# A change to a kernel

A Trainium2 kernel in Tile for eight cores. Each change is traced through the code before it is run; then its result is given, and at the end why.

## The inputs

From the reference program:

~~~python
D_MODEL = 1024
BATCH = 1
SEQ = 256
DEPTH = 2
GRID_W = 64
CTX_LEN = 256
N_MIXERS = 2
N_ATTN_LAYERS = (DEPTH + 1) // 2
N_POOL_LAYERS = DEPTH // 2
N_MOD = 6
N_HEADS = 8
HEAD_DIM = 64
V_DIM = 2 * HEAD_DIM
ROPE_THETA = 10000.0
Q_BLOCK = 128
POOL_WINDOWS = (2, 4, 8, 16)
N_POOL_GROUPS = 4
POOL_GROUP_DIM = D_MODEL // N_POOL_GROUPS
N_EXPERTS = 32
N_EXPERT_GROUPS = 4
EXPERTS_PER_GROUP = N_EXPERTS // N_EXPERT_GROUPS
TOP_K = 2
D_EXPERT = D_MODEL // 2
MOE_BLOCK = 256
NORM_EPS = 1e-6
kernel_name = 'hybrid_diffattn_pool_moe_dit'
_drawn_inputs = setup_float32
def setup_float32(seed: int = 0) -> dict:
    key = jax.random.key(0)
    ks = jax.random.split(key, 26)
    f32 = jnp.float32
    D = D_MODEL
    G = POOL_GROUP_DIM
    def nrm(k, shape, scale):
        return jax.random.normal(k, shape, f32) * scale
    return {
        'x': nrm(ks[0], (BATCH, SEQ, D), 1.0),
        'c': nrm(ks[1], (BATCH, D), 1.0),
        'ctx': nrm(ks[2], (BATCH, CTX_LEN, D), 1.0),
        'c_ctx': nrm(ks[3], (D,), 1.0),
        'ada_w': nrm(ks[4], (DEPTH, D, N_MOD * D), 0.5 * D ** -0.5),
        'ada_b': nrm(ks[5], (DEPTH, N_MOD * D), 0.01),
        'norm1_g': 1.0 + nrm(ks[6], (DEPTH, D), 0.05),
        'norm2_g': 1.0 + nrm(ks[7], (DEPTH, D), 0.05),
        'attn_w_in': nrm(ks[8], (N_ATTN_LAYERS, D, 3 * D), D ** -0.5),
        'attn_w_out': nrm(ks[9], (N_ATTN_LAYERS, N_HEADS * V_DIM, D), (N_HEADS * V_DIM) ** -0.5),
        'attn_q_gain': 1.0 + nrm(ks[10], (N_ATTN_LAYERS, HEAD_DIM), 0.05),
        'attn_k_gain': 1.0 + nrm(ks[11], (N_ATTN_LAYERS, HEAD_DIM), 0.05),
        'attn_lq1': nrm(ks[12], (N_ATTN_LAYERS, HEAD_DIM), 0.1),
        'attn_lk1': nrm(ks[13], (N_ATTN_LAYERS, HEAD_DIM), 0.1),
        'attn_lq2': nrm(ks[14], (N_ATTN_LAYERS, HEAD_DIM), 0.1),
        'attn_lk2': nrm(ks[15], (N_ATTN_LAYERS, HEAD_DIM), 0.1),
        'attn_sub_gain': 1.0 + nrm(ks[16], (N_ATTN_LAYERS, V_DIM), 0.05),
        'pool_w_in': nrm(ks[17], (N_POOL_LAYERS, D, D), D ** -0.5),
        'pool_w_group': nrm(ks[18], (N_POOL_LAYERS, N_POOL_GROUPS, G, G), G ** -0.5),
        'pool_scale': 1.0 + nrm(ks[19], (N_POOL_LAYERS, D), 0.1),
        'pool_w_out': nrm(ks[20], (N_POOL_LAYERS, D, D), D ** -0.5),
        'router_w': nrm(ks[21], (D, N_EXPERTS), D ** -0.5),
        'router_b': nrm(ks[22], (N_EXPERTS,), 0.01),
        'moe_w_gate': nrm(ks[23], (DEPTH, N_EXPERTS, D, D_EXPERT), D ** -0.5),
        'moe_w_up': nrm(ks[24], (DEPTH, N_EXPERTS, D, D_EXPERT), D ** -0.5),
        'moe_w_down': nrm(ks[25], (DEPTH, N_EXPERTS, D_EXPERT, D), D_EXPERT ** -0.5),
    }
def setup_float32(seed=0):
    import zlib
    import numpy as np
    out = dict(_drawn_inputs(seed))
    spreads = {}
    factors = {'attn_q_gain': 5.665, 'attn_lq2': 8.0, 'router_b': 3.139}
    for name, (base, spread) in spreads.items():
        noise = np.random.default_rng([zlib.crc32(name.encode()), seed]).standard_normal(out[name].shape)
        drawn = base * np.exp(spread * noise) if base else spread * noise
        out[name] = jnp.asarray(drawn.astype(out[name].dtype))
    for name, factor in factors.items():
        out[name] = (out[name] * factor).astype(out[name].dtype)
    return out
def setup_inputs():
    return {k: jnp.asarray(v).astype(jnp.bfloat16) for k, v in setup_float32(0).items()}
~~~

## The kernel

This version passes the check below. Parts that the changes do not touch are left out, as marked.

~~~python
import numpy as np
import concourse.bass as bass
import concourse.tile as tile
from concourse import mybir
BF = mybir.dt.bfloat16
F32 = mybir.dt.float32
F16 = mybir.dt.float16
I32 = mybir.dt.int32
AF = mybir.ActivationFunctionType
OP = mybir.AluOpType
AX = mybir.AxisListType
ALL = ("core_a", "core_b", "hbm")
GROUPS = [list(range(8))]
EPS = 1e-6
CAP = 64
def input_shard_spec():
    ex = (None, ALL, None, None)
    return {
        "c": (None, ALL),
        "c_ctx": (ALL,),
        "ada_w": (None, ALL, None),
        "attn_w_out": (None, None, ALL),
# ... lines 23 to 30 left out
def _tables():
    L = 256
    row = np.repeat(np.arange(4, dtype=np.float32), 64)
    col = np.tile(np.arange(64, dtype=np.float32), 4)
# ... lines 35 to 37 left out
    cos = np.tile(np.cos(ang).T, (2, 1))
    sin = np.tile(np.sin(ang).T, (2, 1))
# ... lines 40 to 46 left out
    ident = np.eye(128, dtype=np.float32)
    upper = np.triu(np.ones((128, 128), np.float32), 1)
    ones = np.ones((128, 128), np.float32)
# ... lines 50 to 52 left out
    iota = np.tile(np.arange(1, CAP + 1, dtype=np.float32), (128, 1))
# ... lines 54 to 67 left out
def kernel(tc, ins, outs):
    nc = tc.nc
    V, S, G, T, SP = nc.vector, nc.scalar, nc.gpsimd, nc.tensor, nc.sync
# ... lines 71 to 76 left out
    with contextlib.ExitStack() as st:
        P = st.enter_context(tc.sbuf_pool(name="persist", bufs=1))
        WP = st.enter_context(tc.sbuf_pool(name="weights", bufs=12))
        SC = st.enter_context(tc.sbuf_pool(name="scratch", bufs=4))
        SB = st.enter_context(tc.sbuf_pool(name="work", bufs=1))
        PS = st.enter_context(tc.psum_pool(name="psum", bufs=8))
        def ps(shape, dt=F32, name="ps"):
            return PS.tile(shape, dt, name=name, tag="ps")
        cnt = [0]
        def sb(shape, dt=F32, name=None):
            cnt[0] += 1
            return P.tile(shape, dt, name=f"{name or 't'}_{cnt[0]}")
        def wtile(shape, dt, name):
            return SC.tile(shape, dt, name=name, tag="s8")
# ... lines 91 to 98 left out
        bufs = [ev1, ev1b, evs] + evl + evb
        cc = st.enter_context(tc.collective(replica_groups=GROUPS, shared_outs=[t[:] for t in bufs], sems=16))
        st.enter_context(tc.manual_schedule(engines={mybir.EngineType.PE, mybir.EngineType.DVE, mybir.EngineType.Activation, mybir.EngineType.Pool, mybir.EngineType.SP}))
        semi = [0]
        def xchg(dst, src, **kw):
            sem = cc.sems[semi[0]]
            semi[0] += 1
            inc = cc.remote_dma_broadcast_einops(dst, src, remote_sem=sem, **kw)
            cc.wait_inc(sem, inc, acquire=[dst])
        def half(key, b):
            return ev[key].rearrange("p r f -> p (r f)")[:, b * 1024:(b + 1) * 1024].rearrange("p (r f) -> p r f", r=8)
        AG = dict(repeat="R p f -> S p R f")
        A2A = dict(rearrange="R p S f -> S p R f")
        stream = []
        WINDOW = 3
        def after(d, other):
            tc.add_manual_dep(d.ins, other.ins.name, mybir.DependencyInfo(mybir.DependencyClass.Sync, mybir.DependencyReason.DATA), reason="window")
        def bulk(out, in_):
            d = SP.dma_start(out=out, in_=in_)
            if len(stream) >= WINDOW:
                after(d, stream[-WINDOW])
            stream.append(d)
            return d
        def col(ap):
            return ap.rearrange("(p o) -> p o", o=1)
        def row(ap):
            return ap.rearrange("(o p) -> o p", o=1)
# ... lines 126 to 134 left out
        ada0 = WP.tile([128, 4096], BF, name="ada0", tag="w")
# ... lines 136 to 138 left out
        ident = ids[:, 0:128].bitcast(F16)
# ... lines 140 to 145 left out
        G.dma_start(out=pack[0:96, :], in_=ins["ada_b"].rearrange("i (b p) -> (i b) p", p=128))
        G.dma_start(out=pack[96:112, :], in_=ins["norm1_g"].rearrange("i (b p) -> (i b) p", p=128))
        G.dma_start(out=pack[112:128, :], in_=ins["norm2_g"].rearrange("i (b p) -> (i b) p", p=128))
# ... lines 149 to 153 left out
        onesf = sb([128, 128], F32, "onesf")
# ... lines 155 to 157 left out
        def load_wqkv(i):
            bulk(wqkv[:, :, i * 128:(i + 1) * 128], win[:, :, bass.ds(pid * 128 + i * 1024, 128)])
# ... lines 160 to 165 left out
        ada1 = WP.tile([128, 4096], BF, name="ada1", tag="w")
        ada2 = WP.tile([128, 4096], BF, name="ada2", tag="w")
        ada3 = WP.tile([128, 4096], BF, name="ada3", tag="w")
# ... lines 169 to 184 left out
        def load_experts(L):
            def piece(nm, e, h):
                key = dict(g="moe_w_gate", u="moe_w_up", d="moe_w_down")[nm]
                if (L, nm, e) not in wt:
                    wt[L, nm, e] = WP.tile([128, 4096], BF, name=f"w{nm}{L}{e}", tag="w")
                v = wt[L, nm, e][:].rearrange("p (k f) -> p k f", k=4 if nm == "d" else 8)
                src = ins[key][L, e].rearrange("(k p) f -> p k f", p=128)
                if nm == "d":
                    bulk(v[:, :, h * 512:h * 512 + 512], src[:, :, h * 512:h * 512 + 512])
                else:
                    bulk(v[:, h * 4:h * 4 + 4], src[:, h * 4:h * 4 + 4])
# ... lines 196 to 208 left out
        ones = cst[:, 128:256]
# ... lines 210 to 213 left out
        iota = cst[:, 1024:1024 + CAP]
        SQ = AF.Square
        dummy = sb([128, 1], F32, "dummy")
        def preload(func):
            S.activation(out=dummy[:], in_=eps[:], func=func)
        wz = sb([128, 512], BF, "wz")
        G.memset(wz[:], 0.0)
        def warm(n, w=None):
            p_ = ps([128, 512], name="warm")
            for _ in range(n):
                T.matmul(p_[:], lhsT=wz[:, 0:128] if w is None else w, rhs=wz[:], start=True, stop=True)
        def rsq(dst, ssq, scale=1.0 / 1024):
            S.activation(out=dst, in_=ssq, func=AF.Sqrt, scale=scale, bias=eps[:])
            V.reciprocal(out=dst, in_=dst)
        def hold(i, inst):
            after(stream[i], inst)
        cs = sb([128, 2], F16, "cs")
        S.activation(out=cs[:], in_=cin[:], func=AF.Silu)
# ... lines 232 to 236 left out
        S.copy(out=pay1[:], in_=pm1[:].rearrange("p a b -> p (a b)"))
        xchg(ev1[:], pay1[:], **AG)
        G.dma_start(out=pack3[0:1, :], in_=ins["attn_sub_gain"][0:1, :])
        G.dma_start(out=pack3[1:2, :], in_=row(ins["pool_scale"][0, :]))
# ... lines 241 to 244 left out
        for L in range(2):
# ... lines 246 to 259 left out
        for h in range(2):
            for b in (h * 2, h * 2 + 1):
                if b < 3:
                    junk = SB.tile([128, 1024], BF, name="jk", tag="jk")
                    V.scalar_tensor_tensor(out=junk[:], in0=xt[:, b, :], scalar=1.0, in1=xt[:, b, :], op0=OP.mult, op1=OP.mult, accum_out=ssq[:, b:b + 1])
                else:
                    junk = SB.tile([128, 1024], BF, name="jk2", tag="X")
# ... lines 267 to 270 left out
            for j in range(7):
                for b in (h * 2, h * 2 + 1):
                    T.matmul(pxh[j][:, b * 128:(b + 1) * 128], lhsT=xt[:, b, j * 128:(j + 1) * 128], rhs=dx[:, b, :], start=True, stop=True)
        V.tensor_copy(out=vecs[:], in_=pvec[:, 0:128])
        T.transpose(pvec[:, 128:256], pack2[:], identb)
        mod1 = sb([128, 32], F32, "mod1")
        V.tensor_reduce(out=mod1[:], in_=ev1[:].rearrange("p r f -> p f r"), axis=AX.X, op=OP.add)
        m1 = mod1[:].rearrange("p (m j t) -> p m j t", m=2, j=8)
        V.tensor_tensor(out=m1, in0=m1, in1=vecs[:, 0:16].rearrange("p (m j) -> p m j", m=2).unsqueeze(3).to_broadcast([128, 2, 8, 2]), op=OP.add)
        a1 = sb([128, 8, 2], F32, "a1")
        V.scalar_tensor_tensor(out=a1[:], in0=m1[:, 1], scalar=1.0, in1=vecs[:, 96:104].unsqueeze(2).to_broadcast([128, 8, 2]), op0=OP.add, op1=OP.mult)
        V.tensor_copy(out=colf[:, 0:2], in_=pvec[:, 128:130])
        V.tensor_scalar(out=colf[:, 0:1], in0=colf[:, 0:1], scalar1=0.125, scalar2=None, op0=OP.mult)
        hT = wtile([128, 8, 512], F16, "hT")
        def mod_h(j):
            V.tensor_scalar(out=hT[:, j, 0:256], in0=pxh[j][:, 0:256], scalar1=a1[:, j, 0:1], scalar2=m1[:, 0, j, 0:1], op0=OP.mult, op1=OP.add)
            S.activation(out=hT[:, j, 256:512], in_=pxh[j][:, 256:512], func=AF.Identity, scale=a1[:, j, 1:2], bias=m1[:, 0, j, 1:2])
        mod_h(0)
        pxh[7] = ps([128, 512], name="pxh")
        for b in range(4):
            T.matmul(pxh[7][:, b * 128:(b + 1) * 128], lhsT=xt[:, b, 896:1024], rhs=dx[:, b, :], start=True, stop=True)
        for j in range(1, 8):
            mod_h(j)
        xow = sb([128, 2, 128], BF, "xow")
        V.tensor_copy(out=xow[:], in_=xt[:, 0:2, bass.ds(pid * 128, 128)])
        pk = ps([128, 512], name="pk")
        pq = ps([128, 256], name="pq")
        for j in range(8):
            T.matmul(pk[:], lhsT=wqkv[:, j, 128:256], rhs=hT[:, j, :], start=j == 0, stop=j == 7)
            T.matmul(pq[:], lhsT=wqkv[:, j, 0:128], rhs=hT[:, j, 0:256], start=j == 0, stop=j == 7)
        s1_ = wtile([128, 4096], BF, "s1_")
        sq = s1_[:, 0:768]
        qk = s1_[:, 768:1536].bitcast(F16)
# ... lines 304 to 306 left out
        t2 = s1_[:, 3328:3840].bitcast(F16).rearrange("p (a t) -> p a t", a=2)
        s2_ = wtile([128, 4096], BF, "s2_")
        S.activation(out=sq[:, 256:768], in_=pk[:], func=SQ)
        V.tensor_scalar(out=qk[:, 256:768], in0=pk[:], scalar1=colf[:, 1:2], scalar2=None, op0=OP.mult)
        S.activation(out=sq[:, 0:256], in_=pq[:], func=SQ)
        V.tensor_scalar(out=qk[:, 0:256], in0=pq[:], scalar1=colf[:, 0:1], scalar2=None, op0=OP.mult)
        pv = ps([128, 4, 128], name="pv")
        def v_block(b):
            for j in range(8):
                T.matmul(pv[:, b, :], lhsT=hT[:, j, b * 128:(b + 1) * 128], rhs=wqkv[:, j, 256:384], start=j == 0, stop=j == 7)
        v_block(0)
        prk = ps([128, 6, 2], name="prk")
        for i in range(6):
            o = i * 128 + 256 if i < 4 else (i - 4) * 128
            T.matmul(prk[:, i, :], lhsT=sq[:, o:o + 128], rhs=blkavg[:, 0::64], start=True, stop=True)
        rn = sb([128, 12], F32, "rn")
        S.activation(out=rn[:], in_=prk[:].rearrange("p a b -> p (a b)"), func=AF.Sqrt, bias=eps[:])
        preload(AF.Exp)
        prot = ps([128, 512], name="prot")
        T.matmul(prot[:], lhsT=rot, rhs=qk[:, 0:512], start=True, stop=True)
        rkh = sb([128, 8], F16, "rkh")
        V.reciprocal(out=rn[:], in_=rn[:])
        V.tensor_copy(out=rkh[:], in_=rn[:, 0:8])
        v_block(1)
        pbc = ps([128, 512], name="pbc")
        for kb in range(4):
            for m in range(2):
                T.matmul(pbc[m * 64:m * 64 + 64, kb * 128:(kb + 1) * 128], lhsT=rkh[:, kb * 2 + m:kb * 2 + m + 1].to_broadcast([128, 64]), rhs=ident, start=True, stop=True)
        qk2 = qk[:, 0:512].rearrange("p (a t) -> p a t", a=2)
        G.tensor_tensor(out=t1, in0=qk2, in1=cosT.unsqueeze(1).to_broadcast([128, 2, 256]), op=OP.mult)
        V.tensor_tensor(out=t2, in0=prot[:].rearrange("p (a t) -> p a t", a=2), in1=sinT.unsqueeze(1).to_broadcast([128, 2, 256]), op=OP.mult)
        T.transpose(pvec[:, 256:384], pack3[:], identb)
        plam = ps([128, 2], name="plam")
        lp = sb([128, 2], F32, "lp")
        G.memset(lp[:], 0.0)
        V.tensor_copy(out=colf[:, 2:6], in_=pvec[:, 256:260])
        V.tensor_tensor(out=qf[:, 512:768], in0=pbc[:, 256:512], in1=qk[:, 512:768], op=OP.mult)
        V.tensor_tensor(out=qf[:, 0:512].rearrange("p (a t) -> p a t", a=2), in0=t1, in1=t2, op=OP.add)
        V.tensor_tensor(out=qf[:, 256:512], in0=pbc[:, 0:256], in1=qf[:, 256:512], op=OP.mult)
        V.tensor_scalar(out=colf[:, 2:3], in0=colf[:, 2:3], scalar1=0.8, scalar2=None, op0=OP.mult)
        for m in range(2):
            sl_ = slice(m * 64, m * 64 + 64)
            V.tensor_tensor(out=lp[sl_, m:m + 1], in0=colf[sl_, 4:5], in1=colf[sl_, 5:6], op=OP.mult)
        v_block(2)
        v_block(3)
        S.copy(out=vv, in_=pv[:])
        pr = wtile([128, 4, 512], F16, "pr")
        nmx = sb([128, 4], F32, "nmx")
        sm = sb([128, 4], F32, "sm")
        pss = []
        for qb in range(2):
            for m in range(2):
                p_ = ps([128, 512], name="pS")
                pss.append(p_)
                T.matmul(p_[:], lhsT=qf[m * 64:(m + 1) * 64, qb * 128:(qb + 1) * 128], rhs=qf[m * 64:(m + 1) * 64, 256:768], start=True, stop=True)
        ls = sb([128, 2], F32, "ls")
        nlam = sb([128, 1], F32, "nlam")
        dg = sb([128, 4, 128], F16, "dg")
        def probs(i):
            V.tensor_reduce(out=nmx[:, i:i + 1], in_=pss[i][:], axis=AX.X, op=OP.max, negate=True)
            V.tensor_tensor(out=nmx[:, i:i + 1], in0=nmx[:, i:i + 1], in1=rn[:, 8 + i:9 + i], op=OP.mult)
            S.activation(out=pr[:, i, :], in_=pss[i][:], func=AF.Exp, bias=nmx[:, i:i + 1], scale=rn[:, 8 + i:9 + i], accum_out=sm[:, i:i + 1])
        def diag(i, E):
            if i % 2 == 0:
                E.tensor_scalar(out=dg[:, i, :], in0=ident, scalar1=sm[:, i:i + 1], scalar2=None, op0=OP.mult)
            else:
                E.tensor_scalar(out=dg[:, i, :], in0=ident, scalar1=sm[:, i:i + 1], scalar2=nlam[:, 0:1], op0=OP.mult, op1=OP.mult)
        T.matmul(plam[:], lhsT=onesf[:], rhs=lp[:], start=True, stop=True)
        S.activation(out=ls[:], in_=plam[:], func=AF.Exp)
        probs(0)
        probs(1)
        pmr = ps([128, 80], name="pmr")
        for b in range(80):
            t = ada1 if b < 32 else (ada2 if b < 64 else ada3)
            o = b % 32 if b < 64 else b - 64
            T.matmul(pmr[:, b:b + 1], lhsT=t[:, o * 128:(o + 1) * 128], rhs=cs[:, 0:1], start=True, stop=True)
        V.tensor_tensor(out=nlam[:], in0=ls[:, 1:2], in1=ls[:, 0:1], op=OP.subtract)
        V.tensor_scalar(out=nlam[:], in0=nlam[:], scalar1=-0.2, scalar2=None, op0=OP.add)
        probs(2)
        V.reciprocal(out=sm[:, 0:2], in_=sm[:, 0:2])
# ... lines 387 to 391 left out
        V.tensor_copy(out=pay2[:], in_=pmr[:])
        xchg(ev1b[:], pay2[:], **AG)
        wT = s2_[:, 0:1024].bitcast(F16).rearrange("p (b k q) -> p b k q", b=2, k=4)
        of = s2_[:, 2048:2560].bitcast(F32).rearrange("p (b v) -> p b v", b=2)
# ... lines 396 to 402 left out
        def weights_T(qb):
            for kb in range(4):
                for m in range(2):
                    i = qb * 2 + m
                    T.matmul(pw[qb][:, kb, :], lhsT=pr[:, i, kb * 128:(kb + 1) * 128], rhs=dg[:, i, :], start=m == 0, stop=m == 1)
        def o_block(qb):
            for kb in range(4):
                T.matmul(po_[qb][:], lhsT=wT[:, qb, kb, :], rhs=vv[:, kb, :], start=kb == 0, stop=kb == 3)
        def o_norm(qb):
            S.activation(out=jo[:, qb], in_=po_[qb][:], func=SQ, accum_out=so_[:, qb:qb + 1])
            V.tensor_copy(out=of[:, qb], in_=po_[qb][:])
            rsq(so_[:, qb:qb + 1], so_[:, qb:qb + 1], 1.0 / 128)
            V.tensor_scalar(out=do[:, qb], in0=ident, scalar1=so_[:, qb:qb + 1], scalar2=None, op0=OP.mult)
        weights_T(0)
        for i in (2, 3):
            V.reciprocal(out=sm[:, i:i + 1], in_=sm[:, i:i + 1])
            diag(i, V)
        V.tensor_copy(out=wT[:, 0], in_=pw[0][:])
        weights_T(1)
        o_block(0)
        S.copy(out=wT[:, 1], in_=pw[1][:])
        o_norm(0)
        o_block(1)
        T.matmul(poT[:, 0:128], lhsT=of[:, 0], rhs=do[:, 0], start=True, stop=True)
        o_norm(1)
        T.matmul(poT[:, 128:256], lhsT=of[:, 1], rhs=do[:, 1], start=True, stop=True)
        io = V.tensor_scalar(out=oT[:], in0=poT[:], scalar1=colf[:, 2:3], scalar2=None, op0=OP.mult)
        hold(17, io)
        xchg(ev["e2"], oT[:], **AG)
        modr = sb([128, 80], F32, "modr")
        V.tensor_reduce(out=modr[:], in_=ev1b[:].rearrange("p r f -> p f r"), axis=AX.X, op=OP.add)
        V.tensor_tensor(out=modr[:], in0=modr[:], in1=vecs[:, 16:96], op=OP.add)
        md = modr[:].rearrange("p (m j) -> p m j", j=8)
        own = sb([128, 10], F32, "own")
        V.tensor_copy(out=own[:].unsqueeze(2), in_=md[:, :, bass.ds(pid, 1)])
        IDX = {(0, "g1"): 0, (0, "sh2"): 1, (0, "s2"): 2, (0, "g2"): 3}
        for i, n in enumerate(("sh1", "s1", "g1", "sh2", "s2", "g2")):
            IDX[1, n] = 4 + i
        def own_col(L, n):
            return own[:, IDX[L, n]:IDX[L, n] + 1]
        def own_diag(L, n):
            dd = SB.tile([128, 128], F32, name="dd", tag="dd", bufs=4)
            V.tensor_scalar(out=dd[:], in0=ident, scalar1=own_col(L, n), scalar2=None, op0=OP.mult)
            return dd
        def own_row(dd):
            p_ = ps([128, 128], name="prow")
            T.matmul(p_[:], lhsT=onesf[:], rhs=dd[:], start=True, stop=True)
            o = sb([128, 128], F32, "row")
            S.copy(out=o[:], in_=p_[:])
            return o
        def scale_vec(s_idx, ncol):
            a = sb([128, 8], F32, "a")
            V.scalar_tensor_tensor(out=a[:], in0=md[:, s_idx, :], scalar=1.0, in1=vecs[:, ncol:ncol + 8], op0=OP.add, op1=OP.mult)
            return a
        a2, rwo, rbias, g1r, g2r = {}, {}, {}, {}, {}
        rwown = sb([128, 32], BF, "rwown")
        V.tensor_copy(out=rwown[:].unsqueeze(1), in_=rw[:, bass.ds(pid, 1), :])
        def router_rows(L):
            a2[L] = scale_vec(IDX[L, "s2"], 112 + 8 * L)
            ao = sb([128, 1], F32, "ao")
            V.tensor_copy(out=ao[:], in_=a2[L][:, bass.ds(pid, 1)])
            rwo[L] = sb([128, 32], F32, "rwo")
            V.tensor_scalar(out=rwo[L][:], in0=rwown[:], scalar1=ao[:, 0:1], scalar2=None, op0=OP.mult)
        def router_bias(L):
            prod = SB.tile([128, 8, 32], F32, name="prod", tag="sqx")
            V.tensor_tensor(out=prod[:], in0=rw[:], in1=md[:, IDX[L, "sh2"], :].unsqueeze(2).to_broadcast([128, 8, 32]), op=OP.mult)
            bs = sb([128, 32], F32, "bs")
            V.tensor_reduce(out=bs[:], in_=prod[:].rearrange("p j e -> p e j"), axis=AX.X, op=OP.add)
            V.tensor_tensor(out=bs[0:1, :], in0=bs[0:1, :], in1=rb[:], op=OP.add)
            return bs
        def bias_rows(L, bs):
            pb_ = ps([128, 32], name="pb_")
            T.matmul(pb_[:], lhsT=onesf[:], rhs=bs[:], start=True, stop=True)
            rbias[L] = sb([128, 32], F32, "rbias")
            V.tensor_copy(out=rbias[L][:], in_=pb_[:])
# ... lines 478 to 480 left out
        x0T = SB.tile([128, 256], F32, name="x0T", tag="xT", bufs=2)
        S.copy(out=x0T[:], in_=pxo[:])
        warm(9)
        dd, bs = {}, {}
        dd[0, "g1"] = own_diag(0, "g1")
        router_rows(0)
        bs[0] = router_bias(0)
        dd[0, "g2"] = own_diag(0, "g2")
        router_rows(1)
        bs[1] = router_bias(1)
        dd[1, "g1"] = own_diag(1, "g1")
        dd[1, "g2"] = own_diag(1, "g2")
        def out_proj(L, w, src, xpT, xpt, lkey):
            pT = ps([128, 256], name="pprojT")
            for j in range(8):
                T.matmul(pT[:], lhsT=w[:, j, :], rhs=src[:, j, :], start=j == 0, stop=j == 7)
            pt = ps([128, 2, 128], name="pproj")
            def tok(b):
                for j in range(8):
                    T.matmul(pt[:, b, :], lhsT=src[:, j, b * 128:(b + 1) * 128], rhs=w[:, j, :], start=j == 0, stop=j == 7)
            tok(0)
            if L == 0:
                g1r[0] = own_row(dd[0, "g1"])
            xT = SB.tile([128, 256], F32, name="xT", tag="xT", bufs=2)
            V.scalar_tensor_tensor(out=xT[:], in0=pT[:], scalar=own_col(L, "g1"), in1=xpT[:], op0=OP.mult, op1=OP.add)
            sqx = SB.tile([128, 256], F32, name="sqx", tag="sqx")
            S.activation(out=sqx[:], in_=xT[:], func=SQ)
            pl = ps([128, 2, 33], name="pl")
            for b in range(2):
                T.matmul(pl[:, b, 0:32], lhsT=xT[:, b * 128:(b + 1) * 128], rhs=rwo[L][:], start=True, stop=True)
            for b in range(2):
                T.matmul(pl[:, b, 32:33], lhsT=sqx[:, b * 128:(b + 1) * 128], rhs=onesf[:, 0:1], start=True, stop=True)
            tok(1)
            pay = sb([128, 66], F32, "payl")
            V.tensor_copy(out=pay[:], in_=pl[:].rearrange("p b e -> p (b e)"))
            xchg(evl[L][:], pay[:], **AG)
            xg = SB.tile([128, 2, 128], F32, name="xg", tag="sqx")
            V.tensor_tensor(out=xg[:], in0=pt[:], in1=g1r[L][:].unsqueeze(1).to_broadcast([128, 2, 128]), op=OP.mult)
            xb = sb([128, 2, 128], BF, "xb")
            hold((20, 46)[L], V.tensor_tensor(out=xb[:], in0=xg[:], in1=xpt[:], op=OP.add))
            xchg(ev[lkey], xb[:].rearrange("p b d -> p (b d)"), **AG)
            xtok = SB.tile([128, 2, 128], F32, name="xtok", tag="xtok", bufs=2)
            V.tensor_tensor(out=xtok[:], in0=xg[:], in1=xpt[:], op=OP.add)
            return xT, xtok
        x1T, x1t = out_proj(0, wo, ev["e2"], x0T, xow, "e3")
        bias_rows(0, bs[0])
        bias_rows(1, bs[1])
        warm(4)
        def moe(L, xkey, a2a_key, meanwhile):
            lgs = sb([128, 2, 33], F32, "lgs")
            el = evl[L][:].rearrange("p r (b e) -> p b e r", b=2)
            r2 = sb([128, 2], F32, "r2")
            V.tensor_reduce(out=lgs[:, :, 32:33], in_=el[:, :, 32:33], axis=AX.X, op=OP.add)
            S.activation(out=r2[:], in_=lgs[:, :, 32], func=AF.Sqrt, scale=1.0 / 1024, bias=eps[:])
            preload(AF.Exp)
            V.tensor_reduce(out=lgs[:, :, 0:32], in_=el[:, :, 0:32], axis=AX.X, op=OP.add)
            V.reciprocal(out=r2[:], in_=r2[:])
            lg = sb([128, 2, 32], F32, "lg")
            for b in range(2):
                V.scalar_tensor_tensor(out=lg[:, b, :], in0=lgs[:, b, 0:32], scalar=r2[:, b:b + 1], in1=rbias[L][:], op0=OP.mult, op1=OP.add)
            mx = sb([128, 2], F32, "mx")
            V.tensor_reduce(out=mx[:], in_=lg[:], axis=AX.X, op=OP.max, negate=True)
            pb = sb([128, 2, 32], F32, "pb")
            for b in range(2):
                S.activation(out=pb[:, b, :], in_=lg[:, b, :], func=AF.Exp, bias=mx[:, b:b + 1])
            xn = wtile([128, 2, 1024], F16, "xn")
            xg = ev[xkey].rearrange("p r (b d) -> p b r d", b=2)
            for b in range(2):
                S.activation(out=xn[:, b, :].rearrange("p (r d) -> p r d", r=8), in_=xg[:, b], func=AF.Copy, scale=r2[:, b:b + 1])
            warm(7, xg[:, 0, 0, :])
            top = sb([128, 2, 4, 8], F32, "top")
            for b in range(2):
                for g in range(4):
                    V.max(out=top[:, b, g, :], in_=pb[:, b, g * 8:(g + 1) * 8])
            sc, gv, vv2 = pads[L]
            V.tensor_tensor(out=sc[:, :, 0:4], in0=top[:, :, :, 0], in1=top[:, :, :, 1], op=OP.add)
            V.tensor_reduce(out=gv[:, :, 0:1], in_=sc[:], axis=AX.X, op=OP.max)
            scr = sb([128, 2, 8], F32, "scr")
            for b in range(2):
                V.match_replace(out=scr[:, b, :], in_to_replace=gv[:, b, :], in_values=sc[:, b, :], imm_value=-20.0)
            gm = sb([128, 2, 4], F32, "gm")
            V.tensor_tensor(out=gm[:], in0=scr[:, :, 0:4], in1=sc[:, :, 0:4], op=OP.not_equal)
            pmk = sb([128, 2, 32], F32, "pmk")
            V.tensor_tensor(out=pmk[:].rearrange("p b (g e) -> p (b g) e", g=4), in0=pb[:].rearrange("p b (g e) -> p (b g) e", g=4),
                            in1=gm[:].rearrange("p b g -> p (b g)").unsqueeze(2).to_broadcast([128, 8, 8]), op=OP.mult)
            t8 = sb([128, 2, 8], F32, "t8")
            for b in range(2):
                V.max(out=t8[:, b, :], in_=pmk[:, b, :])
            V.tensor_copy(out=vv2[:, :, 0:2], in_=t8[:, :, 0:2])
            pmr_ = sb([128, 2, 32], F32, "pmr_")
            for b in range(2):
                V.match_replace(out=pmr_[:, b, :], in_to_replace=vv2[:, b, :], in_values=pmk[:, b, :], imm_value=-20.0)
            mine = bass.ds(pid * 4, 4)
            sob = sb([128, 2, 4], F16, "sob")
            V.tensor_tensor(out=sob[:], in0=pmr_[:, :, mine], in1=pmk[:, :, mine], op=OP.not_equal)
            pp = ps([128, 2, 4], name="pp")
            T.matmul(pp[:, 0, :], lhsT=upper, rhs=sob[:, 0, :], start=True, stop=True)
            T.matmul(pp[:, 1, :], lhsT=ones, rhs=sob[:, 0, :], start=True, stop=False)
            T.matmul(pp[:, 1, :], lhsT=upper, rhs=sob[:, 1, :], start=False, stop=True)
            warm(3)
            p1 = sb([128, 2, 4], F16, "p1")
            V.scalar_tensor_tensor(out=p1[:], in0=pp[:], scalar=1.0, in1=sob[:], op0=OP.add, op1=OP.mult)
            Sm = SB.tile([128, 8, CAP], F16, name="Sm", tag="Sm")
            V.tensor_tensor(out=Sm[:], in0=iota.unsqueeze(1).to_broadcast([128, 8, CAP]),
                            in1=p1[:].rearrange("p b e -> p (b e)").unsqueeze(2).to_broadcast([128, 8, CAP]), op=OP.is_equal)
            Sv = Sm[:].rearrange("p (b e) s -> p b (e s)", b=2)
            den = sb([128, 2], F32, "den")
            V.tensor_tensor(out=den[:], in0=t8[:, :, 0], in1=t8[:, :, 1], op=OP.add)
            V.reciprocal(out=den[:], in_=den[:])
            gat = sb([128, 2, 4], F32, "gat")
            V.tensor_tensor(out=gat[:], in0=pmk[:, :, mine], in1=den[:].unsqueeze(2).to_broadcast([128, 2, 4]), op=OP.mult)
            X = SB.tile([128, 8, 4 * CAP], F16, name="X", tag="X")
            for q in range(4):
                pg = ps([128, 2, 4 * CAP], name="pg")
                for jj in range(2):
                    j = q * 2 + jj
                    for b in range(2):
                        T.matmul(pg[:, jj, :], lhsT=xn[:, b, j * 128:(j + 1) * 128], rhs=Sv[:, b, :], start=b == 0, stop=b == 1)
                for jj in range(2):
                    j = q * 2 + jj
                    if jj == 0:
                        V.tensor_scalar(out=X[:, j, :], in0=pg[:, jj, :], scalar1=a2[L][:, j:j + 1], scalar2=md[:, IDX[L, "sh2"], j:j + 1], op0=OP.mult, op1=OP.add)
                    else:
                        S.activation(out=X[:, j, :], in_=pg[:, jj, :], func=AF.Identity, scale=a2[L][:, j:j + 1], bias=md[:, IDX[L, "sh2"], j:j + 1])
            preload(AF.Silu)
            Gm = SB.tile([128, 8, CAP], F16, name="Gm", tag="Gm")
            V.tensor_tensor(out=Gm[:], in0=Sm[:], in1=gat[:].rearrange("p b e -> p (b e)").unsqueeze(2).to_broadcast([128, 8, CAP]), op=OP.mult)
            pgt = ps([128, 2, 256], F16, name="pgt")
            for pr_ in range(2):
                for b in range(2):
                    T.transpose(pgt[:, pr_, b * 128:(b + 1) * 128], Gm[:, b * 4 + pr_ * 2:b * 4 + pr_ * 2 + 2, :].rearrange("p e s -> p (e s)"), ident)
            GT = SB.tile([128, 2, 256], F16, name="GT", tag="GT")
            S.copy(out=GT[:], in_=pgt[:])
            acts = {}
            meanwhile()
            def gate_up(e):
                ph = ps([128, 2, 4, CAP], name="ph")
                for gi, nm in enumerate("gu"):
                    w = wt[L, nm, e][:].rearrange("p (k f) -> p k f", k=8)
                    for f in range(4):
                        for k in range(8):
                            T.matmul(ph[:, gi, f, :], lhsT=w[:, k, f * 128:(f + 1) * 128], rhs=X[:, k, e * CAP:(e + 1) * CAP], start=k == 0, stop=k == 7)
                sl = SB.tile([128, 4, CAP], F32, name="sl", tag="sl", bufs=2)
                S.activation(out=sl[:], in_=ph[:, 0], func=AF.Silu)
                acts[e] = SB.tile([128, 4, CAP], BF, name="ac", tag="ac", bufs=4)
                V.tensor_tensor(out=acts[e][:], in0=sl[:], in1=ph[:, 1], op=OP.mult)
            ys = [SB.tile([128, 1024], BF, name="y", tag="y", bufs=2) for _ in range(2)]
            def down(pr_, hf):
                py = ps([128, 512], name="py")
                for f in range(4):
                    for i in range(2):
                        w = wt[L, "d", pr_ * 2 + i][:].rearrange("p (k f) -> p k f", k=4)
                        T.matmul(py[i * 64:(i + 1) * 64, :], lhsT=acts[pr_ * 2 + i][:, f, :], rhs=w[:, f, hf * 512:(hf + 1) * 512], start=f == 0, stop=f == 3)
                V.tensor_copy(out=ys[pr_][:, hf * 512:hf * 512 + 256], in_=py[:, 0:256])
                S.copy(out=ys[pr_][:, hf * 512 + 256:hf * 512 + 512], in_=py[:, 256:512])
            gate_up(0)
            gate_up(1)
            gate_up(2)
            down(0, 0)
            down(0, 1)
            gate_up(3)
            po = [ps([128, 512], name="po") for _ in range(4)]
            def scatter(pr_, hf):
                for b in range(2):
                    T.matmul(po[hf * 2 + b][:], lhsT=GT[:, pr_, b * 128:(b + 1) * 128], rhs=ys[pr_][:, hf * 512:(hf + 1) * 512], start=pr_ == 0, stop=pr_ == 1)
            scatter(0, 0)
            scatter(0, 1)
            part = wtile([128, 2, 8, 128], BF, "part")
            warm(2)
            down(1, 0)
            warm(2)
            scatter(1, 0)
            warm(2)
            down(1, 1)
            scatter(1, 1)
            for hf in range(2):
                for b in range(2):
                    o = part[:, b, hf * 4:hf * 4 + 4, :]
                    i_ = po[hf * 2 + b][:].rearrange("p (s d) -> p s d", s=4)
                    if b == 0:
                        V.tensor_copy(out=o, in_=i_)
                    else:
                        ip = S.copy(out=o, in_=i_)
            if L == 0:
                hold(38, ip)
                preload(AF.Sqrt)
            for b in range(2):
                xchg(half(a2a_key, b), part[:, b], **A2A)
        def token_sum(key, b, L, xpt, o, res):
            pc = ps([128, 128], name="pc")
            e = half(key, b)
            for r in range(8):
                T.matmul(pc[:], lhsT=identb, rhs=e[:, r, :], start=r == 0, stop=r == 7)
            V.tensor_tensor(out=o[:, b], in0=pc[:], in1=g2r[L][:], op=OP.mult)
            V.tensor_tensor(out=res[:, b], in0=o[:, b], in1=xpt[:, b], op=OP.add)
        shb = sb([128, 8, 128], F16, "shb")
        def meanwhile0():
            g2r[0] = own_row(dd[0, "g2"])
            g1r[1] = own_row(dd[1, "g1"])
            g2r[1] = own_row(dd[1, "g2"])
            S.copy(out=shb[:], in_=md[:, IDX[1, "sh1"], :].unsqueeze(2).to_broadcast([128, 8, 128]))
        moe(0, "e3", "e4", meanwhile0)
        psh = ps([128, 256], name="psh")
        for j in range(8):
            T.matmul(psh[:], lhsT=shb[:, j, :], rhs=pwin[:, j, :], start=j == 0, stop=j == 7)
        a11 = scale_vec(IDX[1, "s1"], 104)
        aw = wtile([128, 8, 256], F16, "aw")
        for j in range(8):
            if j % 3 < 2:
                V.tensor_scalar(out=aw[:, j, :], in0=pwin[:, j, :], scalar1=a11[:, j:j + 1], scalar2=None, op0=OP.mult)
            else:
                S.activation(out=aw[:, j, :], in_=pwin[:, j, :], func=AF.Copy, scale=a11[:, j:j + 1])
        brow = sb([128, 256], F32, "brow")
        S.copy(out=brow[:], in_=psh[:])
        warm(4)
        pcT = ps([128, 256], name="pcT")
        for b in range(2):
            for r in range(8):
                T.matmul(pcT[:, b * 128:(b + 1) * 128], lhsT=half("e4", b)[:, r, :], rhs=identb, start=r == 0, stop=r == 7)
        x2b = sb([128, 256], BF, "x2b")
        V.scalar_tensor_tensor(out=x2b[:], in0=pcT[:], scalar=own_col(0, "g2"), in1=x1T[:], op0=OP.mult, op1=OP.add)
        xchg(ev["e5"], x2b[:], **AG)
        x2T = SB.tile([128, 256], F32, name="x2T", tag="xT", bufs=2)
        V.scalar_tensor_tensor(out=x2T[:], in0=pcT[:], scalar=own_col(0, "g2"), in1=x1T[:], op0=OP.mult, op1=OP.add)
        sq2 = SB.tile([128, 256], F32, name="sqx", tag="sqx")
        S.activation(out=sq2[:], in_=x2T[:], func=SQ)
        ps2 = ps([128, 2], name="ps2")
        for b in range(2):
            T.matmul(ps2[:, b:b + 1], lhsT=sq2[:, b * 128:(b + 1) * 128], rhs=onesf[:, 0:1], start=True, stop=True)
        pays = sb([128, 2], F32, "pays")
        hold(40, S.copy(out=pays[:], in_=ps2[:]))
        xchg(evs[:], pays[:], **AG)
        tsum = SB.tile([128, 2, 128], F32, name="tsum", tag="sqx")
        x2t = SB.tile([128, 2, 128], F32, name="x2t", tag="xtok", bufs=2)
        for b in range(2):
            token_sum("e4", b, 0, x1t, tsum, x2t)
        e5 = ev["e5"]
        warm(2)
        pu = ps([128, 2, 256], name="pu")
        for b in range(2):
            for j in range(8):
                T.matmul(pu[:, b, :], lhsT=e5[:, j, b * 128:(b + 1) * 128], rhs=aw[:, j, :], start=j == 0, stop=j == 7)
        r3 = sb([128, 2], F32, "r3")
        V.tensor_reduce(out=r3[:], in_=evs[:].rearrange("p r f -> p f r"), axis=AX.X, op=OP.add)
        rsq(r3[:], r3[:])
        u = sb([128, 2, 256], F16, "u")
        for b in range(2):
            V.scalar_tensor_tensor(out=u[:, b, :], in0=pu[:, b, :], scalar=r3[:, b:b + 1], in1=brow[:], op0=OP.mult, op1=OP.add)
        pd = [ps([128, 256], name="pd") for _ in range(2)]
        dT = sb([128, 2, 256], F16, "dT")
        for b in range(2):
            for c in range(2):
                T.matmul(pd[c][:], lhsT=u[:, b, c * 128:(c + 1) * 128], rhs=pm[:, b, :], start=b == 0, stop=b == 1)
        V.tensor_copy(out=dT[:, 0], in_=pd[0][:])
        S.copy(out=dT[:, 1], in_=pd[1][:])
        py0 = ps([128, 256], name="py0")
        for c in range(2):
            T.matmul(py0[:], lhsT=pwg[:, c, :], rhs=dT[:, c, :], start=c == 0, stop=c == 1)
        y0 = sb([128, 256], F16, "y0")
        iy = V.tensor_scalar(out=y0[:], in0=py0[:], scalar1=colf[:, 3:4], scalar2=None, op0=OP.mult)
        hold(44, iy)
        xchg(ev["e6"], y0[:], **AG)
        warm(7)
        x3T, x3t = out_proj(1, pwo, ev["e6"], x2T, x2t, "e7")
        warm(5)
        moe(1, "e7", "e8", lambda: None)
        warm(7)
        tsum = SB.tile([128, 2, 128], F32, name="tsum", tag="sqx")
        x4 = SB.tile([128, 2, 128], BF, name="x4", tag="x4")
        for b in range(2):
            token_sum("e8", b, 1, x3t, tsum, x4)
            xchg(half("e9", b), x4[:, b], **AG)
        for b in range(2):
            eng = SP if b == 0 else S
            eng.dma_start(out=outs[0][0, b * 128:(b + 1) * 128, :], in_=half("e9", b).rearrange("p r d -> p (r d)"))
~~~

## The check

Each version is built for the chip and then run in the instruction-level simulator with its race detector on. The run must end, and the outputs must be finite and agree with the reference within bounds. A version can fail by a data race, a semaphore race, a deadlock, NaN or inf, wrong values, a read of memory that it has not written, or a refusal by the build. The simulator fills memory that was never written with NaN and refuses most reads of bytes that still belong to an earlier tile. Tile gives a tile its slot at its first write; tiles of one tag take their slots in the order in which the code first writes them, while other ready work may be reordered; a deadlock over slots is found when the kernel is built. The race detector takes semaphore waits and drains, with what follows from them, as order. Queue order serves between TensorE's matmuls and transposes, except in the row-tile case below; on another engine it does not order a compute instruction's write after an earlier compute instruction's read, whatever the distance. It also counts as data races, when nothing orders them, two engines on one PSUM bank and 32-partition quadrant, reads included; two matmuls from different row tiles of one tiling mode into one bank and quadrant; and two Pool instructions in which different Q7 cores both read or both write the same 16 partitions, the cores being counted from each operand's start partition. A wait on an engine's compute instruction covers its earlier compute instructions. Most reads of SBUF or PSUM bytes last written under another tensor's name are refused, padding included.

## Change 1, to the kernel above

~~~diff
--- before.py
+++ after.py
@@ -525,8 +525,69 @@
         x1T, x1t = out_proj(0, wo, ev["e2"], x0T, xow, "e3")
         bias_rows(0, bs[0])
         bias_rows(1, bs[1])
+        shb = sb([128, 8, 128], F16, "shb")
+        g2r[0] = own_row(dd[0, "g2"])
+        g1r[1] = own_row(dd[1, "g1"])
+        g2r[1] = own_row(dd[1, "g2"])
+        S.copy(out=shb[:], in_=md[:, IDX[1, "sh1"], :].unsqueeze(2).to_broadcast([128, 8, 128]))
         warm(4)
-        def moe(L, xkey, a2a_key, meanwhile):
+        def second_round(L, e, xn, p1, gat, po):
+            N2 = 3 * CAP
+            pk = wtile([128, 3584], F16, "pk")
+            Xx = pk[:, 0:8 * N2].rearrange("p (k s) -> p k s", k=8)
+            Sm2 = pk[:, 1536:1920].rearrange("p (b s) -> p b s", b=2)
+            Gm2 = pk[:, 1920:2304].rearrange("p (b s) -> p b s", b=2)
+            GT2 = pk[:, 2304:2816].rearrange("p (c t) -> p c t", c=2)
+            ac2 = pk[:, 2816:3584].bitcast(BF).rearrange("p (f s) -> p f s", f=4)
+            pr2 = SB.tile([128, 3, 2], F32, name="pr2", tag="pr2")
+            for c in range(3):
+                G.tensor_scalar(out=pr2[:, c], in0=p1[:, :, e], scalar1=-1.0, scalar2=float(CAP * (c + 1)), op0=OP.mult, op1=OP.add)
+            rows = (128, N2 - 128)
+            for b in range(2):
+                for c in range(3):
+                    S.activation(out=Sm2[:, b, c * CAP:(c + 1) * CAP], in_=iota, func=AF.Abs, bias=pr2[:, c, b:b + 1])
+            S.activation(out=Sm2, in_=Sm2, func=AF.Relu, scale=-1.0, bias=onesf[:, 0:1])
+            for j in range(8):
+                pg = ps([128, N2], name="pgx")
+                for b in range(2):
+                    T.matmul(pg[:], lhsT=xn[:, b, j * 128:(j + 1) * 128], rhs=Sm2[:, b, :], start=b == 0, stop=b == 1)
+                S.activation(out=Xx[:, j, :], in_=pg[:], func=AF.Identity, scale=a2[L][:, j:j + 1], bias=md[:, IDX[L, "sh2"], j:j + 1])
+            G.tensor_tensor(out=Gm2, in0=Sm2, in1=gat[:, :, e:e + 1].to_broadcast([128, 2, N2]), op=OP.mult)
+            for c in range(2):
+                pgt = ps([128, 256], F16, name="pgtx")
+                for b in range(2):
+                    T.transpose(pgt[0:rows[c], b * 128:(b + 1) * 128], Gm2[:, b, c * 128:c * 128 + rows[c]], ident)
+                S.copy(out=GT2[0:rows[c], c, :], in_=pgt[0:rows[c], :])
+            wx = []
+            for key in ("moe_w_gate", "moe_w_up"):
+                w = wtile([128, 8, 512], BF, "wx")
+                G.dma_start(out=w[:], in_=ins[key][L, e].rearrange("(k p) f -> p k f", p=128))
+                wx.append(w)
+            for f in range(4):
+                ph = ps([128, 2, N2], name="phx")
+                for gi in range(2):
+                    for k in range(8):
+                        T.matmul(ph[:, gi, :], lhsT=wx[gi][:, k, f * 128:(f + 1) * 128], rhs=Xx[:, k, :], start=k == 0, stop=k == 7)
+                up = []
+                for gi, func in enumerate((AF.Silu, AF.Copy)):
+                    up.append(SB.tile([128, N2], F32, name="upx", tag="sl", bufs=2))
+                    S.activation(out=up[gi][:], in_=ph[:, gi, :], func=func)
+                G.tensor_tensor(out=ac2[:, f, :], in0=up[0][:], in1=up[1][:], op=OP.mult)
+            w = wtile([128, 4, 1024], BF, "wx")
+            G.dma_start(out=w[:], in_=ins["moe_w_down"][L, e].rearrange("(k p) f -> p k f", p=128))
+            yx = []
+            for c in range(2):
+                yx.append(SB.tile([128, 1024], BF, name="yx", tag="y", bufs=2))
+                for hf in range(2):
+                    py = ps([128, 512], name="pyx")
+                    for f in range(4):
+                        T.matmul(py[0:rows[c], :], lhsT=ac2[:, f, c * 128:c * 128 + rows[c]], rhs=w[:, f, hf * 512:(hf + 1) * 512], start=f == 0, stop=f == 3)
+                    S.copy(out=yx[c][0:rows[c], hf * 512:hf * 512 + 512], in_=py[0:rows[c], :])
+            for hf in range(2):
+                for b in range(2):
+                    for c in range(2):
+                        T.matmul(po[hf * 2 + b][:], lhsT=GT2[0:rows[c], c, b * 128:(b + 1) * 128], rhs=yx[c][0:rows[c], hf * 512:(hf + 1) * 512], start=False, stop=False)
+        def moe(L, xkey, a2a_key):
             lgs = sb([128, 2, 33], F32, "lgs")
             el = evl[L][:].rearrange("p r (b e) -> p b e r", b=2)
             r2 = sb([128, 2], F32, "r2")
@@ -577,9 +638,16 @@
             T.matmul(pp[:, 0, :], lhsT=upper, rhs=sob[:, 0, :], start=True, stop=True)
             T.matmul(pp[:, 1, :], lhsT=ones, rhs=sob[:, 0, :], start=True, stop=False)
             T.matmul(pp[:, 1, :], lhsT=upper, rhs=sob[:, 1, :], start=False, stop=True)
-            warm(3)
+            ptot = ps([128, 4], name="ptot")
+            for b in range(2):
+                T.matmul(ptot[:], lhsT=ones, rhs=sob[:, b, :], start=b == 0, stop=b == 1)
+            po = [ps([128, 512], name="po") for _ in range(4)]
+            for t in po:
+                T.matmul(t[:], lhsT=wz[:, 0:128], rhs=wz[:], start=True, stop=False)
             p1 = sb([128, 2, 4], F16, "p1")
             V.scalar_tensor_tensor(out=p1[:], in0=pp[:], scalar=1.0, in1=sob[:], op0=OP.add, op1=OP.mult)
+            mxi = sb([128, 1], I32, "mxi")
+            V.tensor_reduce(out=mxi[:], in_=ptot[:], axis=AX.X, op=OP.max)
             Sm = SB.tile([128, 8, CAP], F16, name="Sm", tag="Sm")
             V.tensor_tensor(out=Sm[:], in0=iota.unsqueeze(1).to_broadcast([128, 8, CAP]),
                             in1=p1[:].rearrange("p b e -> p (b e)").unsqueeze(2).to_broadcast([128, 8, CAP]), op=OP.is_equal)
@@ -603,16 +671,14 @@
                     else:
                         S.activation(out=X[:, j, :], in_=pg[:, jj, :], func=AF.Identity, scale=a2[L][:, j:j + 1], bias=md[:, IDX[L, "sh2"], j:j + 1])
             preload(AF.Silu)
+            E = mybir.EngineType
+            most = nc.values_load(mxi[0:1, 0:1], engines=[E.PE, E.Activation, E.Pool], min_val=0, max_val=256)
             Gm = SB.tile([128, 8, CAP], F16, name="Gm", tag="Gm")
             V.tensor_tensor(out=Gm[:], in0=Sm[:], in1=gat[:].rearrange("p b e -> p (b e)").unsqueeze(2).to_broadcast([128, 8, CAP]), op=OP.mult)
-            pgt = ps([128, 2, 256], F16, name="pgt")
-            for pr_ in range(2):
-                for b in range(2):
-                    T.transpose(pgt[:, pr_, b * 128:(b + 1) * 128], Gm[:, b * 4 + pr_ * 2:b * 4 + pr_ * 2 + 2, :].rearrange("p e s -> p (e s)"), ident)
-            GT = SB.tile([128, 2, 256], F16, name="GT", tag="GT")
-            S.copy(out=GT[:], in_=pgt[:])
             acts = {}
-            meanwhile()
+            def more(e):
+                with tc.If(most > CAP):
+                    second_round(L, e, xn, p1, gat, po)
             def gate_up(e):
                 ph = ps([128, 2, 4, CAP], name="ph")
                 for gi, nm in enumerate("gu"):
@@ -624,7 +690,6 @@
                 S.activation(out=sl[:], in_=ph[:, 0], func=AF.Silu)
                 acts[e] = SB.tile([128, 4, CAP], BF, name="ac", tag="ac", bufs=4)
                 V.tensor_tensor(out=acts[e][:], in0=sl[:], in1=ph[:, 1], op=OP.mult)
-            ys = [SB.tile([128, 1024], BF, name="y", tag="y", bufs=2) for _ in range(2)]
             def down(pr_, hf):
                 py = ps([128, 512], name="py")
                 for f in range(4):
@@ -634,15 +699,25 @@
                 V.tensor_copy(out=ys[pr_][:, hf * 512:hf * 512 + 256], in_=py[:, 0:256])
                 S.copy(out=ys[pr_][:, hf * 512 + 256:hf * 512 + 512], in_=py[:, 256:512])
             gate_up(0)
+            more(0)
+            pgt = ps([128, 2, 256], F16, name="pgt")
+            for pr_ in range(2):
+                for b in range(2):
+                    T.transpose(pgt[:, pr_, b * 128:(b + 1) * 128], Gm[:, b * 4 + pr_ * 2:b * 4 + pr_ * 2 + 2, :].rearrange("p e s -> p (e s)"), ident)
+            GT = SB.tile([128, 2, 256], F16, name="GT", tag="GT")
+            S.copy(out=GT[:], in_=pgt[:])
             gate_up(1)
+            more(1)
             gate_up(2)
+            more(2)
+            more(3)
+            ys = [SB.tile([128, 1024], BF, name="y", tag="y", bufs=2) for _ in range(2)]
             down(0, 0)
             down(0, 1)
             gate_up(3)
-            po = [ps([128, 512], name="po") for _ in range(4)]
             def scatter(pr_, hf):
                 for b in range(2):
-                    T.matmul(po[hf * 2 + b][:], lhsT=GT[:, pr_, b * 128:(b + 1) * 128], rhs=ys[pr_][:, hf * 512:(hf + 1) * 512], start=pr_ == 0, stop=pr_ == 1)
+                    T.matmul(po[hf * 2 + b][:], lhsT=GT[:, pr_, b * 128:(b + 1) * 128], rhs=ys[pr_][:, hf * 512:(hf + 1) * 512], start=False, stop=pr_ == 1)
             scatter(0, 0)
             scatter(0, 1)
             part = wtile([128, 2, 8, 128], BF, "part")
@@ -673,13 +748,7 @@
                 T.matmul(pc[:], lhsT=identb, rhs=e[:, r, :], start=r == 0, stop=r == 7)
             V.tensor_tensor(out=o[:, b], in0=pc[:], in1=g2r[L][:], op=OP.mult)
             V.tensor_tensor(out=res[:, b], in0=o[:, b], in1=xpt[:, b], op=OP.add)
-        shb = sb([128, 8, 128], F16, "shb")
-        def meanwhile0():
-            g2r[0] = own_row(dd[0, "g2"])
-            g1r[1] = own_row(dd[1, "g1"])
-            g2r[1] = own_row(dd[1, "g2"])
-            S.copy(out=shb[:], in_=md[:, IDX[1, "sh1"], :].unsqueeze(2).to_broadcast([128, 8, 128]))
-        moe(0, "e3", "e4", meanwhile0)
+        moe(0, "e3", "e4")
         psh = ps([128, 256], name="psh")
         for j in range(8):
             T.matmul(psh[:], lhsT=shb[:, j, :], rhs=pwin[:, j, :], start=j == 0, stop=j == 7)
@@ -743,7 +812,7 @@
         warm(7)
         x3T, x3t = out_proj(1, pwo, ev["e6"], x2T, x2t, "e7")
         warm(5)
-        moe(1, "e7", "e8", lambda: None)
+        moe(1, "e7", "e8")
         warm(7)
         tsum = SB.tile([128, 2, 128], F32, name="tsum", tag="sqx")
         x4 = SB.tile([128, 2, 128], BF, name="x4", tag="x4")
~~~

### Trace

**1. The hunks, in order.**
- Before `moe`: `shb`, three `own_row` calls and one `S.copy` move up from `meanwhile0`. They touch tag `ps` and persistent tiles.
- `second_round` is new. It touches tags `s8`, `pr2`, `sl`, `y` and `ps`, Pool DMAs and `po`.
- After `pp`: `warm(3)` goes; `ptot`, four early `po` tiles with a zero matmul each, and `mxi` come.
- After `preload(AF.Silu)`: `values_load` into `most` on PE, Activation and Pool; `more(e)` wraps `second_round` in `tc.If(most > CAP)`.
- `pgt`/`GT` move behind `gate_up(0)`; `ys` moves behind `more(3)`; `scatter` uses `start=False`.
- `meanwhile` goes away.

**2. Moved rows.** `own_row` reads `dd[0,"g2"]`, `dd[1,"g1"]` and `dd[1,"g2"]`, all written before `out_proj(0)`. Tag `dd` has `bufs=4` and four tiles, so none loses its slot. The results are persistent `sb` tiles, and `g1r[1]` and `g2r` are first read later, in `out_proj(1)` and `token_sum`. `shb` reads `md`, complete since `modr`. Each `prow` bank frees at its `S.copy`. Every reader still follows its writer.

**3. PSUM slots.** There are eight. The order of first writes is `pp`, `ptot`, `po` 0 to 3 (six held), then `pg` q=0 and q=1 (eight). `pg` q=2 needs a slot back: `pp` is released by `p1`, `ptot` by the reduce into `mxi`, both on DVE and neither dependent on `pg`. From there `po` holds four slots and four circulate. `ph`, `pgt`, `py` and the `warm` tiles are used singly or nearly so; inside the If `pgx`, `pgtx`, `phx` and `pyx` free after one ACT read. No cycle forms.

**4. Does accumulation into `po` still start from zero?** `T.matmul(t[:], lhsT=wz[:, 0:128], rhs=wz[:], start=True, stop=False)` writes 512 fp32 columns on 128 partitions, the whole bank. `wz` was memset to zero. The Trainium skill's PSUM page says a first matmul clears the bits and then sets them where it writes, so every later `start=False` adds. No other tile shares a bank. `scatter(0,*)` adds, `scatter(1,*)` closes with `stop=True`, and `part` reads after that. With or without the extra round the sum is right.

**5. Row tiles.** In `second_round`, c=0 has 128 contraction rows and c=1 has `rows[1]` = 192-128 = 64, both starting at partition 0. The K=64 matmuls all use the first row tile; the K=128 ones use the full array. No two different row tiles of one mode meet in `po`.

**6. Tag `s8`, four slots of 8 KiB.** `pk` is 3584 × 2 = 7168 bytes; each `wx` is 4096 × 2 = 8192. `xn` now lives until `more(3)`. Live at the peak: `xn`, `pk`, gate, up = four. Does the fifth, the down weight, wait for ever? It takes the slot of gate, whose last reader is the f=3 matmul; that matmul needs only `Xx` and `wx`. Its consumers need `sl` slots, not `s8`. So the slot returns. The next expert's `pk` follows the previous round's last `po` matmul. `hT`, `s1_`, `s2_` and `pr` have their last readers in attention; `part` and `aw` have theirs before the second `moe` needs all slots. The suspicion is closed by the reader `rhs=Xx[:, k, :]`.

**7. Inside `pk`.** `Xx` 0:1536 (8×192), `Sm2` 1536:1920 (2×192), `Gm2` 1920:2304, `GT2` 2304:2816 (2×256), `ac2` 2816:3584 (4×192). They are disjoint and each is written before it is read. `GT2[0:64, 1]` and `yx[1][0:64]` are written and read on the same 64 rows, so the unwritten upper half is never touched.

**8. One-hot values.** `pr2` is 64(c+1) - p1. Abs gives |iota + 64(c+1) - p1|, zero for p1 = 65 at c=0, iota=1, and for p1 = 256 at c=2, iota=64. Relu(1 - that) gives 1 there and 0 elsewhere, since all values are integers exact in fp16. An unselected token has p1=0 and lands at 65 or more, hence 0. The first round covers 1 to 64, so no token is counted twice.

**9. Tags `sl` and `y`.** `upx` takes 768 bytes of a 1024-byte slot; two per f, freed by the Pool multiply. `yx` uses both `y` slots and ends with the `po` matmuls. `ys` is first written by `down(0,0)`, after `more(3)`. Keeping `ys` and `down` behind the last round avoids a third live tile.

**10. Engine legality.** Pool reads `p1`, `gat`, `Sm2` and `up`, all in SBUF; PSUM is read by ACT. The branch uses only PE, ACT and Pool, exactly the engines given `most`. Its DMAs come from Pool, so `stream` indices in `hold(38, ...)`, `hold(40, ...)` and the rest do not move. The transpose writes fp16 from fp16, with contiguous even runs. `phx` is 2×192×4 = 1536 bytes, inside one bank.

**11. `most`.** `ptot` is the ones matrix times `sob`, so every partition holds the counts of the core's four experts; the maximum is at most 256 and matches `max_val`. `mxi` is an I32 output of a `max` reduction of whole numbers, which is no low-precision sum. `values_load` reads partition 0, written by that reduce, and Tile supplies the wait. The mean load is 512/32 = 16 tokens, so the branch is probably skipped; its result is right if taken.

**12. Does a skipped block leave a later wait unmet?** DVE writes `ys` into slots last held by `yx`, and PE's `scatter` follows the block's matmuls into `po`. The language describes `If` as a discrete unit whose semaphores Tile generates, so the untaken path is Tile's to account for. The printed lines add no manual wait inside the block. This stays the least visible point, without a line that breaks it.

**13. GT move.** `Gm` is written by DVE before; `pgt` is read by `S.copy` before `scatter(0,0)`. `acts` has four buffers for four experts, and the order of the `gate_up` calls, hence of weight slot release, is unchanged.

**14. Weighing.** No fault follows from the printed lines. The riskiest new access is the conditional accumulation into `po` from `second_round`, closed by the zero matmul with `start=True` over the whole bank. What risk remains lies in how the builder takes the branch. The forecast is a pass.

Verdict before the run: it passes the check (chance of passing: 74 in 100).

### Result

The version passed the check.

## Why change 1 passed

A near version deadlocked:

~~~text
concourse.bass_interp.DeadlockException: Deadlock detected!
Tile yx_1918 (needed by I-1770, BassTileConditionalBlock from kernel.py::680) is waiting for a slot of tag 'y' of pool 'work' (bufs=2); only 1 of that tag's slots is held (by y_917), but this control-flow block can't start until as many are free as its body uses.
If the tiles on a line above must be live at the same time, raise bufs= for their tag or give some of them another tag.
Core 0, ins I-223, InstDMACopy from kernel.py::117 deadlocked waiting for instruction I-1995, InstTensorCopy from kernel.py::738 to complete in instruction I-223
[cut]
~~~

From that version to this one:

~~~diff
--- before.py
+++ after.py
@@ -691,5 +691,4 @@
                 acts[e] = SB.tile([128, 4, CAP], BF, name="ac", tag="ac", bufs=4)
                 V.tensor_tensor(out=acts[e][:], in0=sl[:], in1=ph[:, 1], op=OP.mult)
-            ys = [SB.tile([128, 1024], BF, name="y", tag="y", bufs=2) for _ in range(2)]
             def down(pr_, hf):
                 py = ps([128, 512], name="py")
@@ -712,8 +711,9 @@
             gate_up(2)
             more(2)
+            more(3)
+            ys = [SB.tile([128, 1024], BF, name="y", tag="y", bufs=2) for _ in range(2)]
             down(0, 0)
             down(0, 1)
             gate_up(3)
-            more(3)
             def scatter(pr_, hf):
                 for b in range(2):
~~~

The weak point is the place of `more(3)` relative to `down(0, 0)`. Tag `y` has `bufs=2`. Inside `second_round`, `yx.append(...)` runs for two values of `c`, and both tiles are still read in the closing `po` matmuls, so the block needs both slots. `down(0, 0)` first writes `ys[0]`, and its last readers are `scatter(0, 0)` and `scatter(0, 1)`.

In the near version `more(3)` stood after `down(0, 1)` and before those readers. `ys[0]` held one slot, two more were needed, and three do not fit in two. The message says so: `yx_1918` waits while one slot is held by `y_917`, and the block "can't start until as many are free as its body uses". That rule comes from the message. The release lay behind the block that waited for it. The stalled `InstDMACopy` I-223, waiting for I-1995, is likely a consequence.

Here `more(3)` precedes `down(0, 0)`, so no `ys` tile of the same `moe` call has been written when any of its blocks starts, and Tile gives a slot at first write; the first call's `ys` tiles have their last readers in its own `scatter` calls. `down(0, 0)` then takes a slot that a finished `yx` has left. The extra sums stay right because `T.matmul(t[:], lhsT=wz[:, 0:128], rhs=wz[:], start=True, stop=False)` opens each `po` bank before any `start=False`.

On a chip. No chip run of this version is shown, and a pass in the simulator leaves that open.

The trace in hindsight. The forecast was right. Step 9 decided it: `ys` behind the last round "avoids a third live tile", two `yx` plus `ys[0]`. It did not state the message's rule that a block needs its slots free before it starts.

Step 3 is false in "free after one ACT read": `phx` has two, Silu and Copy. Step 6 is false in "needs only `Xx` and `wx`": the f=3 matmul also needs a `phx` slot of tag `ps`, which returns.

Step 11's "probably skipped" is a guess: no printed line gives the loads, so which arm ran is unknown. The pass settles that the build finds slots for the blocks, step 12's doubt for the arms that ran, and nothing about how the other arm runs.

To carry over. When a conditional block allocates from a tag that outside code shares, and tiles that the block does not use are written before it and read after it, count the tag's slots that those tiles hold, and check that the rest cover all the block uses.
